# A change to a kernel

A Trainium2 kernel in raw Bass. Each change is traced through the code before it is run; then its result is given, and at the end why.

## The inputs

From the reference program:

~~~python
D_MODEL = 1024
BATCH = 1
SEQ = 512
DEPTH = 1
HEAD_DIM = 64
N_DIFF_HEADS = 4
DIFF_V_DIM = 2 * HEAD_DIM
N_SB_HEADS = 8
DIFF_QK_WIDTH = N_DIFF_HEADS * 2 * HEAD_DIM
DIFF_V_WIDTH = N_DIFF_HEADS * DIFF_V_DIM
SB_WIDTH = N_SB_HEADS * HEAD_DIM
MIX_WIDTH = DIFF_V_WIDTH + SB_WIDTH
QKV_WIDTH = 2 * DIFF_QK_WIDTH + DIFF_V_WIDTH + 3 * SB_WIDTH
QKV_SPLITS = (DIFF_QK_WIDTH, 2 * DIFF_QK_WIDTH, 2 * DIFF_QK_WIDTH + DIFF_V_WIDTH,
              2 * DIFF_QK_WIDTH + DIFF_V_WIDTH + SB_WIDTH,
              2 * DIFF_QK_WIDTH + DIFF_V_WIDTH + 2 * SB_WIDTH)
D_FF = 2816
CONV_WIDTH = 3
N_BUCKETS = 32
MAX_DISTANCE = 128
Q_BLOCK = 128
RMS_EPS = 1e-6
GRID_W = 64
CTX_LEN = 256
N_Q_HEADS = 8
N_KV_HEADS = 2
GROUP = N_Q_HEADS // N_KV_HEADS
WINDOW = 128
BLOCK = 128
ROPE_THETA = 10000.0
N_FOURIER_GROUPS = 4
FOURIER_GROUP_CH = 128
FOURIER_W = N_FOURIER_GROUPS * FOURIER_GROUP_CH
Q_W = N_Q_HEADS * HEAD_DIM
KV_W = N_KV_HEADS * HEAD_DIM
EPS = 1e-6
NEG = -1e30
def setup_inputs(seed=0):
    out = dict(first_inputs(seed))
    for name, value in second_inputs(seed + 1).items():
        if name != "x":
            out[name + "_2"] = value
    return out
def setup_inputs(seed=0):
    import zlib
    import numpy as np
    out = dict(_drawn_inputs(seed))
    spreads = {}
    factors = {'lambda_q1': 3.856,
     'lambda_k1': 2.799,
     'lambda_q2': 23.482,
     'conv_b': 6.78,
     'ctx_2': 3.563,
     'b_mod_2': 6.204,
     'g_pre1_2': 6.377,
     'g_post1_2': 6.934,
     'g_pre2_2': 4.413,
     'g_post2_2': 6.575,
     'sink_2': 8.0,
     'conv_b_2': 42.199}
    for name, (base, spread) in spreads.items():
        noise = np.random.default_rng([zlib.crc32(name.encode()), seed]).standard_normal(out[name].shape)
        drawn = base * np.exp(spread * noise) if base else spread * noise
        out[name] = __import__('jax').numpy.asarray(drawn.astype(out[name].dtype))
    for name, factor in factors.items():
        out[name] = (out[name] * factor).astype(out[name].dtype)
    return out
~~~

## The kernel

This version passes the check below. Parts that the changes do not touch are left out, as marked.

~~~python
import math
import numpy as np
import concourse.bass as bass
from concourse import mybir
T = 512
D = 1024
NF = 22
EPS = 1e-6
LAM_INIT = 0.2
NEG = -1e30
ZCAP = 320.0
SBNEG = -1e5
# ... lines 13 to 24 left out
_CC = [("ident", 128), ("ones", 128), ("tri", 128), ("blk", 128), ("sbmask", 512), ("mlow", 128), ("mhigh", 128),
       ("perm", 128), ("cc", 128), ("sc", 128)]
CCOL = {}
_at = 0
for _n, _w in _CC:
    CCOL[_n] = (_at, _at + _w)
# ... lines 31 to 33 left out
AHEAD = 5
_FIRST = ["sq0", "sk0", "dq0", "dk0", "sv0", "sv1", "sv2", "sv3", "sq1", "sk1", "dv0", "dv1", "dv2", "dv3", "dq1",
          "dk1", "sq2", "sk2", "dq2", "dk2", "sq3", "sk3", "dq3", "dk3"]
_STREAM = [("w_oa", 4), ("w_ob", 4), ("w_up", 44), ("w_down", 22), ("w_k2", 1), ("w_q2", 3), ("w_v2", 1), ("w_q3", 1), ("w_f2", 4), ("w_g2", 16), ("w_dft", 2),
           ("w_p", 8), ("w_out2", 8), ("w_up2", 44), ("w_down2", 22)]
CH = {n: i for i, n in enumerate(_FIRST)}
_at = len(_FIRST)
for _n, _w in _STREAM:
    CH[_n] = _at
    _at += _w
NCHUNK = _at
def build(nc, a, out):
# ... lines 46 to 49 left out
    for name, size in [("H", 32768), ("A", 49152), ("M", 32768), ("X", 16384), ("W", 40960), ("P", 12288),
# ... lines 51 to 54 left out
    def at(name, region, off, shape, dt=f32):
        return nc.alloc_sbuf_tensor_at(name, shape, dt, offset=R[region] + off).ap()
# ... lines 57 to 71 left out
    cchi = at("cchi", "A", 47104, [128, 256], f32r)
    cclo = at("cclo", "A", 48128, [128, 256], f32r)
    identb = at("identb", "K", kk + 4096, [128, 128], bf16)
    mlowb = at("mlowb", "K", kk + 4352, [128, 128], bf16)
    mhighb = at("mhighb", "K", kk + 4608, [128, 128], bf16)
# ... lines 77 to 92 left out
    G_a, G_b, G_c, G_d, G_r, G_s = (at(n, "G", 2048 * i, [128, T])
                                    for i, n in enumerate(("G_a", "G_b", "G_c", "G_d", "G_r", "G_s")))
    G_abcd = (G_a, G_b, G_c, G_d)
    onehot = at("onehot", "M", 0, [33, 640])
    tbl = at("tbl", "M", 2560, [33, 4, 128])
    onehotr = at("onehotr", "E", 0, [33, 640], f32r)
    tblhi = at("tblhi", "E", 2560, [33, 4, 128], f32r)
    tbllo = at("tbllo", "A", 40960, [33, 4, 128], f32r)
    brow = at("brow", "M", 4608, [128, 4, 640])
    VS = at("VS", "A", 0, [128, 4, T])
    VD = at("VD", "A", 8192, [128, 4, T])
    QK = {f"{n}{j}": at(f"{n}_{j}", "A", 16384 + 4096 * i + 2048 * j, [128, T])
          for i, n in enumerate(("sq", "sk", "dq", "dk")) for j in range(2)}
    BW = at("BW", "A", 32768, [128, 4, 512])
    DL = [at(f"DL{i}", "A", 40960 + 4096 * i, [128, 2, 512]) for i in range(2)]
# ... lines 108 to 110 left out
    r1 = at("r1", "E", 6144, [128, T])
    macc4 = at("macc4", "E", 0, [128, 4, 512])
    mix_at = {4: ("M", 0, 2048), 5: ("M", 4096, 6144), 0: ("M", 8192, 10240), 6: ("M", 12288, 14336),
              1: ("M", 16384, 18432), 2: ("M", 20480, 22528), 7: ("A", 16384, 20480), 3: ("A", 24576, 28672)}
    MIX = {k: (at(f"mix{k}hi", r, hi, [128, T], f32r), at(f"mix{k}lo", r, lo, [128, T], f32r))
           for k, (r, hi, lo) in mix_at.items()}
    Z = [at(f"Z{i}", "M", 24576 + 4096 * i, [128, 2, T]) for i in range(2)]
    L0 = at("L0", "X", 0, [128, 2, 512])
    L1 = at("L1", "X", 4096, [128, 2, 384])
    L2 = at("L2", "X", 7168, [128, 2, 256])
    L3 = [at(f"L3{i}", "X", 9216 + 1024 * i, [128, 2, 128]) for i in range(2)]
    lhi = [at("L0hi", "G", 0, [128, 2, 512], f32r), at("L1hi", "G", 4096, [128, 2, 384], f32r),
           at("L2hi", "G", 7168, [128, 2, 256], f32r),
           [at(f"L3{i}hi", "G", 9216 + 1024 * i, [128, 2, 128], f32r) for i in range(2)]]
    llo = [at("L0lo", "X", 0, [128, 2, 512], f32r), at("L1lo", "X", 4096, [128, 2, 384], f32r),
           at("L2lo", "X", 7168, [128, 2, 256], f32r),
           [at(f"L3{i}lo", "X", 9216 + 1024 * i, [128, 2, 128], f32r) for i in range(2)]]
    trir = at("trir", "G", 11264, [128, 128], f32r)
    onesr = at("onesr", "G", 11776, [128, 128], f32r)
    sbr = at("sbr", "X", 11264, [128, T])
    sbt = at("sbt", "X", 13312, [128, T])
    Y_A = at("Y_A", "A", 0, [128, 8, T])
    Y_M = at("Y_M", "M", 0, [128, 8, T])
    PART_O = at("PART_O", "H", 0, [128, 8, T])
    ACTV = at("ACTV", "A", 0, [128, NF, T])
    C = [at(f"C{i}", "M", 2048 * i, [128, T]) for i in range(4)]
    sacc = at("sacc", "M", 6144, [128, T])
    d_at = [("M", 8192), ("M", 12288), ("H", 0), ("H", 4096)]
    Dhi = [at(f"Dhi{i}", *d_at[i], [128, T], f32r) for i in range(4)]
    Dlo = [at(f"Dlo{i}", d_at[i][0], d_at[i][1] + 2048, [128, T], f32r) for i in range(4)]
    Xc = at("Xc", "M", 8192, [128, 8, 256])
    HChi = at("HChi", "M", 16384, [128, 8, 256], f32r)
    HClo = at("HClo", "M", 24576, [128, 8, 256], f32r)
    sq_m = [at(f"sq_m{i}", "M", 2048 * i, [128, T]) for i in range(15)]
    n_v = [[G_a, G_b, sq_m[3]], [G_a, G_b, sq_m[14]]]
    N_PE = 6
    v_pe = [sq_m[8 + c][:, 0:256] for c in range(N_PE)]
    sq_p = [G_s, G_b, G_a, G_c, G_d, sq_m[0], sq_m[1], sq_m[2]]
    sq_s = [at(f"sq_s{i}", "A", 32768 + 2048 * i, [128, T]) for i in range(8)]
    sq_a = [G_c, G_d, sq_m[0], sq_m[1], sq_m[4], sq_m[5], sq_m[6], sq_m[7]]
    sq_b = [G_c, G_d, *sq_m[8:14]]
    Q2 = at("Q2", "A", 0, [128, 4, T])
    K2 = at("K2", "A", 8192, [128, T])
    V2 = at("V2", "A", 10240, [128, 4, 128])
# ... lines 155 to 160 stand in the diff
    Ft = at("Ft", "A", 14336, [128, 4, T])
    Fs = at("Fs", "A", 22528, [128, 4, T])
    dftlo = [at(f"dftlo{i}", "P", 4096 * i, [128, 1024], f32r) for i in range(2)]
    AThi = at("AThi", "A", 30720, [128, 4, T], f32r)
# ... lines 165 to 171 stand in the diff
    PB = [[at("PB00", "E", 0, [128, 640]), at("PB01", "E", 2560, [128, 640])],
          [at("PB10", "E", 5120, [128, 640]), at("PB11", "K", kk + 1024, [128, 640])]]
    PT2 = at("PT2", "G", 0, [128, 2, 2, 640])
    ABhi = at("ABhi", "H", 0, [128, 4, 4, 256], f32r)
    ABlo = at("ABlo", "H", 16384, [128, 4, 4, 256], f32r)
    FOhi = at("FOhi", "A", 14336, [128, 4, T], f32r)
    FOlo = at("FOlo", "A", 22528, [128, 4, T], f32r)
    MGhi = at("MGhi", "H", 0, [128, 8, T], f32r)
    MGlo = at("MGlo", "H", 16384, [128, 8, T], f32r)
    mt = [(at("mt0", "G", 3072, [128, T]), at("mt1", "G", 5120, [128, T])),
          (at("mt2", "G", 7168, [128, T]), at("mt3", "G", 9216, [128, T]))]
    PS = nc.alloc_psum_tensor("PS", [128, 8, T], f32).ap()
    class Events(dict):
        def __missing__(self, name):
            self[name] = nc.alloc_semaphore(name)
            return self[name]
    q = Events()
    RS = {n: i + 1 for i, n in enumerate(("x", "p0a", "p0b", "s", "ctx", "p1a", "n0a", "p1b", "n0b", "p2a", "p2b", "n1a", "n1b",
                                          "p3a", "p3b"))}
    STAT = {n: i + 1 for i, n in enumerate(("x", "p0a", "p0b", "s", "p1a", "p1b", "p2a", "p2b", "p3a", "p3b"))}
    HALF = {"a": slice(0, 256), "b": slice(256, 512)}
    FULL = slice(0, T)
    SQ_BANK = {(0, "a"): 6, (0, "b"): 4, (1, "a"): 6, (1, "b"): 6}
    DN_ORDER = (6, 7, 0, 1, 2, 3, 4, 5)
    PY = {0: 0, 1: 10, 2: 25, 3: 35}
    SQ = {0: 0, 1: 10, 2: 26, 3: 36}
    PA = {0: 0, 1: 9, 2: 23, 3: 32}
    XN = {0: 0, 1: 16, 2: 32, 3: 48}
    def nth(h):
        return 8 if h == "b" else 0
    def source(i):
        if i < len(_FIRST):
            return a["w_" + _FIRST[i][:2]][int(_FIRST[i][2])]
        name = [n for n, _ in _STREAM if CH[n] <= i][-1]
        n = i - CH[name]
        if name == "w_p":
            return a["w_pf" if n % 2 else "w_pa"][n // 2]
        if name in ("w_k2", "w_v2"):
            return a["w_kv2"][int(name == "w_v2")]
        if name == "w_q3":
# ... lines 212 to 223 left out
    def load_to(e, state, n):
        while state[0] < min(n, NCHUNK):
            i = state[0]
            if i >= NS:
                e.wait_ge(q["w_done"], i - NS + 1)
            if CH["w_oa"] <= i < CH["w_up"]:
                dst, src = raw[i % NS].rearrange("p (o c) -> p o c", o=2), source_o(i)
                e.dma_start(dst[:, :, 0:384], src[0]).then_inc(q[f"raw_o{i % NS}"], 16)
                e.dma_start(dst[:, :, 384:512], src[1]).then_inc(q[f"raw{i % NS}"], 16)
                state[0] += 1
                continue
            if i < 4:
                e.dma_start(raw[i][:, 512:1024], source(i)[:, 512:1024]).then_inc(q[f"raw{i}"], 16)
                state[0] += 1
                continue
            e.dma_start(raw[i % NS], source(i)).then_inc(q[f"raw{i % NS}"], 16)
            state[0] += 1
# ... lines 241 to 290 left out
    def products(e, o, lhs, rhs, first, last, own=False):
# ... lines 292 to 318 left out
    QK_NTH = {n: i + 1 for i, n in enumerate(["sq0", "sk0", "dq0", "dk0"] + [n for n in UNITS if n[1] != "v"])}
    V_NTH = {n: i + 1 for i, n in enumerate([n for n in UNITS if n[1] == "v"])}
# ... lines 321 to 323 left out
    for t, n in enumerate(HALVES):
        for p, m in enumerate(((n + 1) // 2, n // 2)):
# ... lines 326 to 340 left out
    O_PRIOR = [max([p for p in range(o) if O_BANK[p] == b], default=None) for o, b in enumerate(O_BANK)]
# ... lines 342 to 366 left out
    HN = {h: n for n, h in enumerate(HEADS)}
    def a_geom(p):
        qb, j = p // 4, p % 4
        k0, k1 = max(qb - 1, 0), min(qb + 1, 3)
        return qb, j, k0, k1 - k0 + 1
# ... lines 372 to 378 left out
    def sync_program(e):
        ld = [0]
        def const(name, dst, lo, hi):
            e.dma_start(dst, a["consts"][:, lo:hi]).then_inc(q["l_ones" if name == "ones" else "l_masks"], 16)
# ... lines 383 to 385 left out
            e.dma_start(raw[i][:, 0:512], source(i)[:, 0:512]).then_inc(q[f"raw_o{i}"], 16)
        for i in range(1, 4):
            e.dma_start(X[:, 2 * i:2 * i + 2, :], a["x"][:, 2 * i:2 * i + 2, :]).then_inc(q[f"l_x{i}"], 16)
            load_to(e, ld, i)
        load_to(e, ld, 4)
        e.dma_start(vec[:, ng:NV], a["vec"][:, ng:NV]).then_inc(q["l_vec"], 16)
        const("ones", ones, *CCOL["ones"])
        e.dma_start(onehot, a["onehot"]).then_inc(q["l_onehot"], 16)
        load_to(e, ld, 5)
        const("ident", ident, *CCOL["ident"])
        const("tri", tri, *CCOL["tri"])
        const("blk", blk, *CCOL["blk"])
        const("sbmask", sbmask, *CCOL["sbmask"])
        mod_load(e, 0)
        mod_load(e, 1)
        load_to(e, ld, 4 + NS)
        e.wait_ge(q["brow"], 5)
        e.dma_start(a["scratch"], brow).then_inc(q["l_brow"], 16)
        mod_load(e, 2)
        mod_load(e, 3)
        e.wait_ge(q["l_brow"], 16)
        win = bass.AP(tensor=a["scratch"].tensor, offset=127, ap=[[4 * 640 - 1, 128], [640, 4], [1, 512]])
        e.dma_start(BW, win).then_inc(q["l_brow"], 16)
        for t in range(len(HALVES)):
            load_to(e, ld, LEFT[t] + NS)
            for n in range(4, 16):
                if T_MOD_AT[n - 2] == t:
                    mod_load(e, n)
        load_to(e, ld, CH["w_oa"] + 1 + NS)
        e.wait_ge(q["sb_tri"], 16)
        e.wait_ge(q["mix"], HN["sb", 3] + 1)
        e.dma_start(X, a["x"]).then_inc(q["l_xback"], 16)
        load_to(e, ld, CH["w_up"] + NS)
        e.wait_ge(q["w_done"], CH["w_up"])
        e.dma_start(Xc, a["ctx"]).then_inc(q["l_xback"], 16)
        mod_load(e, 16)
        mod_load(e, 17)
        load_to(e, ld, CH["w_down"] + NS)
# ... lines 424 to 432 stand in the diff
        e.wait_ge(q["n_lo"], 16)
        e.dma_start(ropeC, a["rope"][:, 0, :]).then_inc(q["l_rope"], 16)
        e.dma_start(ropeS, a["rope"][:, 1, :]).then_inc(q["l_rope"], 16)
        load_to(e, ld, CH["w_p"] + NS)
        e.wait_ge(q["w_done"], CH["w_p"])
        mod_load(e, 40)
        mod_load(e, 41)
        for o, ns in enumerate(((42, 43), (44,), (45, 46), (47,))):
            load_to(e, ld, CH["w_out2"] + o + NS)
            for n in ns:
                mod_load(e, n)
        load_to(e, ld, NCHUNK)
        for c in range(0, 8, 2):
            e.wait_ge(q["x_new"], XN[3] + c + 2)
            e.dma_start(out[:, c:c + 2, HALF["a"]], X[:, c:c + 2, HALF["a"]]).then_inc(q["l_out"], 16)
        for c in (0, 2, 6, 4):
            if c < N_PE:
                e.wait_ge(q["x_out"], c + 2)
            else:
                e.wait_ge(q["x_new"], XN[3] + 8 + c - N_PE + 2)
            e.dma_start(out[:, c:c + 2, HALF["b"]], X[:, c:c + 2, HALF["b"]]).then_inc(q["l_out"], 16)
        e.wait_ge(q["l_out"], 128)
        e.nop().then_inc(q["end"], 1)
    def tensor_program(e):
        def acc_columns(g, bank, at):
            e.wait_ge(q["mod_acc"], MOD_OPS[4 * g + 4])
            for n in range(4):
                for v in range(mod_vectors(g)):
                    last = e.matmul(PS[:, bank, at + 2 * n + v:at + 2 * n + v + 128], mod_sum(g, v)[:, 128 * n:128 * n + 128],
                                    ones, start=True, stop=True)
            last.then_inc(q["mcol"], 1)
        e.wait_ge(q["warm"], 1)
        for _ in range(5):
            e.matmul(PS[:, 7, 0:384], G_r[:, 0:128], G_r[:, 0:384], start=True, stop=True)
        for k in range(0, 4, 2):
            for j in range(4):
                if k == 0:
                    e.wait_ge(q["w_lo_first"], j + 1)
# ... lines 471 to 568 left out
        def d_scores(s):
            h, qb = d_geom(s)
            n = 128 * (qb + 1)
# ... lines 572 to 574 left out
            for m in range(2):
                p = slice(64 * m, 64 * m + 64)
                last = e.matmul(PS[:, b + m, 0:n], QK[f"dq{h % 2}"][p, 128 * qb:128 * qb + 128],
# ... lines 578 to 587 left out
        def d_values(s):
            h, qb = d_geom(s)
# ... lines 590 to 593 left out
            elif qb == 3:
                e.wait_ge(q["head_v"], HN["d", h - 1] + 1)
            for i in range(qb + 1):
                last = e.matmul(PS[:, 5, 128 * qb:128 * qb + 128], VD[:, i, 128 * h:128 * h + 128],
                                DT[:, 128 * i:128 * i + 128], start=i == 0, stop=i == qb)
# ... lines 599 to 741 left out
        def down(layer, i0, bank_free):
# ... lines 743 to 751 left out
            for h in "ab":
                for i, o in enumerate(DN_ORDER):
# ... lines 754 to 776 left out
        def group_half_a(layer, cs, sq):
            for k in range(8):
                e.wait_ge(q["n_lo"], 16 * layer + k + 1)
                for j, c in enumerate(cs):
# ... lines 781 to 783 left out
                             k == 7)
                if k == 5:
                    e.wait_ge(q["r_ln"], RS[f"p{layer + 1}b"])
                if layer == 0 and k in (5, 6):
                    squares_sum(layer, "b", 2 * k - 10, sq)
                    squares_sum(layer, "b", 2 * k - 9, sq)
                if layer == 1 and k == 5:
                    for c in range(8):
                        squares_sum(layer, "b", c, sq)
            if layer == 0:
                for c in range(4, 8):
                    squares_sum(layer, "b", c, sq)
        def group_half_b(layer, cs):
            for k in range(5):
                e.wait_ge(q["n_lo"], 16 * layer + 8 + k + 1)
                for j, c in enumerate(cs):
                    products(e, PS[:, j, HALF["b"]], wtile(c, k), (Hhi[:, k, HALF["b"]], Hlo[:, k, HALF["b"]]), k == 0,
                             False)
            for j, c in enumerate(cs):
                for k in range(5, 8):
                    if j == 0:
                        e.wait_ge(q["n_lo"], 16 * layer + 8 + k + 1)
                    last = products(e, PS[:, j, HALF["b"]], wtile(c, k), (Hhi[:, k, HALF["b"]], Hlo[:, k, HALF["b"]]),
                                    False, k == 7)
                last.then_inc(q["w_done"], 1)
        cK, cV = CH["w_k2"], CH["w_v2"]
        e.wait_ge(q["p_y"], PY[1] + 9)
        acc_columns(4, 7, 0)
        acc_columns(5, 7, 8)
        e.wait_ge(q["r_ln"], RS["p1a"])
        for c in range(8):
            squares_sum(0, "a", c, sq_a)
        for g in range(6, 10):
            acc_columns(g, 7, 8 * (g - 4))
        cs = [cK, CH["w_q2"], CH["w_q2"] + 1, CH["w_q2"] + 2]
        e.wait_ge(q["r_ln"], RS["n0a"])
        e.wait_ge(q["p_y"], PY[1] + 15)
        post_stat(PA[1] + 14, 4, HALF["b"])
# ... lines 822 to 835 stand in the diff
                last = e.transpose(PS[:, 4, 128 * i:128 * i + 128], VT[:, 128 * i:128 * i + 128], ident)
            last.then_inc(q["v2_mm"], 1)
# ... lines 838 to 849 stand in the diff
            if i == 0:
                if n == 0:
                    e.wait_ge(q["mod"], 5)
                elif n <= 4:
                    e.wait_ge(q["f_fold"], 2 * n)
                else:
                    e.wait_ge(q["g_ev"], n - 4)
            chunk_product(e, CH["w_f2"] + n, hx, 7, range(4 * i, 4 * i + 4))
            half[0] += 1
# ... lines 859 to 865 stand in the diff
                e.wait_ge(q["v2_ev"], 3)
            else:
                e.wait_ge(q["a_e"], 3 * (p - 1) + 2)
# ... lines 869 to 886 stand in the diff
            e.wait_ge(q["a_n"], 2 * p + 2)
# ... lines 888 to 894 stand in the diff
                for i in range(n):
                    o = 640 * h + 128 * i
                    last = e.transpose(tp[:, o:o + 128], PB[p % 2][h][:, 128 * i:128 * i + 128], ident)
            last.then_inc(q["a_tr"], 1)
        def a_values(v):
            qb, j, k0, nl = a_geom(2 * v)
# ... lines 901 to 915 stand in the diff
            if t % 2 and t >= 3:
# ... lines 917 to 924 stand in the diff
                fill()
        e.wait_ge(q["bm_cc"], 4)
        for n in range(16):
            g, st = n // 4, n % 4
            if n < 4:
                e.wait_ge(q["a_e"], 47)
            else:
                e.wait_ge(q["ab_lo"], n - 3)
            e.wait_ge(q["f_lo"], g + 1)
            products(e, PS[:, n % 4, 0:256], (Fhi[:, g, 128 * st:128 * st + 128], Flo[:, g, 128 * st:128 * st + 128]),
                     (cchi, cclo), True, True).then_inc(q["ab_mm"], 1)
        for c in range(2):
            e.wait_ge(q["w_lo"], CH["w_dft"] + c + 1)
        for g in range(4):
            if g < 2:
                e.wait_ge(q["a_pt"], 16)
            else:
                e.wait_ge(q["fo_lo"], g - 1)
            for r in range(2):
                for i in range(4):
                    trig, s = i // 2, i % 2
                    st = 2 * r + s
                    e.wait_ge(q["ab_lo"], 4 * g + st + 1)
                    x = (ABhi[:, g, st, 128 * trig:128 * trig + 128], ABlo[:, g, st, 128 * trig:128 * trig + 128])
                    w = (parity_first(whi[(CH["w_dft"] + trig) % NS])[:, s, r, :], parity_first(dftlo[trig])[:, s, r, :])
                    last = products(e, PS[:, 4 + g % 2, 256 * r:256 * r + 256], x, w, i == 0, i == 3)
                    if g == 3 and r and s:
                        last.then_inc(q["w_done"], 1)
            if g < 3:
                last.then_inc(q["fo_mm"], 1)
        for o in range(8):
            b, h = 2 * (o % 3), o % 2
            ca, cf = CH["w_p"] + o // 2 * 2, CH["w_p"] + o // 2 * 2 + 1
            if o < 3:
                e.wait_ge(*[(q["ab_lo"], 14), (q["ab_lo"], 16), (q["fo_lo"], 4)][o])
            else:
                e.wait_ge(q["mg_ab"], 2 * (o - 2))
            e.wait_ge(q["a_olo"], 8)
# ... lines 963 to 1032 left out
    def scalar_program(e):
        hs = [0]
        def split_to(n):
            hi_to(e, hs, n)
# ... lines 1037 to 1200 left out
        for n, (o, h) in enumerate(O_LAST):
            cols = HALF[h] if h else FULL
            if h != "b":
                split_to(CH["w_ob"] + min(o // 2, 2) + AHEAD)
# ... lines 1205 to 1259 left out
        for n in range(2 * NF):
            if n in (0, 1):
                split_to(CH["w_up"] + n + 7)
            elif n >= 4:
                split_to(CH["w_up"] + n + AHEAD)
# ... lines 1265 to 1274 left out
        def down(layer, i0):
            ln_exp(e)
            prep_hi(layer, i0, 2)
            for f in range(NF - 2):
                if f + 3 < NF:
                    prep_hi(layer, i0, f + 3)
                split_to(i0 + f + AHEAD)
            split_to(i0 + NF - 2 + AHEAD)
            post = 2 * layer + 1
            for h in "ab":
                for i, o in enumerate(DN_ORDER):
# ... lines 1286 to 1319 left out
        split_to(CH["w_q3"])
# ... lines 1321 to 1326 left out
        act(KC, PS[:, 6, 256:512], ACT.Copy, "kvc_ev")
        e.wait_ge(q["kvc_mm"], 2)
        act(VCt, PS[:, 5, 0:256], ACT.Copy, "kvc_ev")
        e.wait_ge(q["w_done"], CH["w_k2"] + 1)
        act(K2, PS[:, 0, :], ACT.Copy, "qk2_ev")
        for j in range(3):
            e.wait_ge(q["w_done"], CH["w_q2"] + j + 1)
            act(Q2[:, j, :], PS[:, 1 + j, :], ACT.Copy, "qk2_ev")
        split_to(CH["w_f2"])
        e.wait_ge(q["w_done"], CH["w_q3"])
        act(VT, PS[:, 4, :], ACT.Copy, "v2_ev")
        split_to(CH["w_q3"] + AHEAD)
        e.wait_ge(q["w_done"], CH["w_f2"])
        act(Q2[:, 3, :], PS[:, 6, :], ACT.Copy, "qk2_ev")
        e.wait_ge(q["v2_mm"], 1)
        act(V2, PS[:, 4, :].rearrange("p (a b) -> p a b", a=4), ACT.Copy, "v2_ev")
        e.wait_ge(q["v2_mm"], 2)
        act(VC, PS[:, 0, 0:256].rearrange("p (a b) -> p a b", a=2), ACT.Copy, "v2_ev")
        half = [0]
        def fill():
# ... lines 1347 to 1349 left out
                return
            split_to(CH["w_f2"] + n + AHEAD)
            e.wait_ge(q["w_done"], CH["w_f2"] + n + 1)
            if n < 4:
                act(Ft[:, n, 256:512], PS[:, 7, 256:512], ACT.Copy, "f_t")
            if 1 <= n <= 4:
                e.wait_ge(q["f_fold"], 2 * n)
                act(Fhi[:, n - 1, :], Fs[:, n - 1, :], ACT.Copy, "f_hi")
            if n >= 4:
                if n == 4:
                    e.wait_ge(q["bm_cc"], 3)
                    e.wait_ge(q["rp"], 15)
                if n == 18:
                    e.wait_ge(q["bm_cc"], 4)
                act(GT[:, n - 4, :], PS[:, 7, :], ACT.Copy, "g_ev")
        def a_exps(p):
            n = 128 * (a_geom(p)[3] + 2)
            flat = [PS[:, 2 * h:2 * h + 2, :].rearrange("p a b -> p (a b)") for h in range(2)]
            e.wait_ge(q["a_st"], 5 * p + 3)
            if p >= 2:
                e.wait_ge(q["a_tr"], p - 1)
            for h in range(2):
                act(PB[p % 2][h][:, 0:n], flat[h][:, 0:n], ACT.Exp, "a_e", bias=anm[:, p % 2, h:h + 1],
                    scale=0.125, accum_out=asum[:, p % 2, h:h + 1])
            act(ask[:, p % 2, :], ask[:, p % 2, :], ACT.Exp, "a_e")
        def a_turned(p):
            n = 128 * (a_geom(p)[3] + 2)
            tp = PS[:, 4:7, :].rearrange("p a b -> p (a b)")[:, 0:1280].rearrange("p (a b) -> p a b", a=2)
            e.wait_ge(q["a_tr"], p + 1)
            if p >= 2:
                e.wait_ge(q["a_pv"], p // 2)
            act(PT2[:, :, p % 2, 0:n], tp[:, :, 0:n], ACT.Copy, "a_pt")
        def a_out(v):
            qb, j, k0, nl = a_geom(2 * v)
            e.wait_ge(q["a_pv"], v + 1)
            act(AThi[:, j:j + 2, 128 * qb:128 * qb + 128], PS[:, 6, 256:512].rearrange("p (a b) -> p a b", a=2), ACT.Copy,
                "a_ohi")
        fill()
# ... lines 1388 to 1394 stand in the diff
            if t < 16:
                a_exps(t)
            for _ in range(A_FILL[t][0] if t < 18 else 0):
                fill()
            if 0 <= t - 1 < 16:
                a_turned(t - 1)
            for _ in range(A_FILL[t][1] if t < 18 else 0):
                fill()
        for n in range(16):
            e.wait_ge(q["ab_mm"], n + 1)
            if n == 0:
                e.wait_ge(q["w_done"], CH["w_dft"])
            act(ABhi[:, n // 4, n % 4, :], PS[:, n % 4, 0:256], ACT.Copy, "ab_hi")
        split_to(CH["w_dft"] + AHEAD)
        for g in range(4):
            e.wait_ge(q["fo_mm"], g + 1) if g < 3 else e.wait_ge(q["w_done"], CH["w_p"])
            act(by_parity(FOhi[:, g, :]), PS[:, 4 + g % 2, :].rearrange("p (r m) -> p r m", r=2), ACT.Copy, "fo_hi")
        split_to(CH["w_p"] + AHEAD - 1)
        for o in range(8):
            if o % 2 == 0:
                split_to(CH["w_p"] + o + AHEAD)
            for i in (o, 8 + o):
                e.wait_ge(q["g_ev"], i + 1)
                act(GT[:, i, :], GT[:, i, :], ACT.Sigmoid, "sig")
            if o % 2 and o < 7:
                split_to(CH["w_p"] + o + 1 + AHEAD)
            e.wait_ge(q["mg_v"], o + 1)
            if o == 0:
                e.wait_ge(q["w_done"], CH["w_p"])
            act(MGhi[:, o, :], mt[o % 2][0], ACT.Copy, "mg_hi")
        split_to(CH["w_out2"] + AHEAD)
        for o in range(6):
            if o == 0:
                e.wait_ge(q["mg_lo"], 8)
            split_to(CH["w_out2"] + o + AHEAD)
            e.wait_ge(q["w_done"], CH["w_out2"] + o + 1)
            post_chunk(2, o, o, OUT_BANK[o], FULL, o - 2 if o >= 3 else 0)
        ln_exp(e)
# ... lines 1433 to 1461 left out
        split_to(CH["w_up2"] + 4 + AHEAD - 1)
        for n in range(2 * NF):
            f = n // 2
            if n >= 4:
                split_to(CH["w_up2"] + n + AHEAD)
# ... lines 1467 to 1481 left out
    def vector_program(e):
        ls = [0]
        def split_to(n):
            lo_to(e, ls, n)
        def tt(o, x, y, op, sem):
            return e.tensor_tensor(o, x, y, op).then_inc(q[sem], 1)
# ... lines 1488 to 1493 left out
        def first_lo(i):
            e.wait_ge(q["w_hi_first"], i + 1)
            tt(wlo[i][:, 0:512], raw[i][:, 0:512], whi[i][:, 0:512].bitcast(f32), ALU.subtract, "w_lo_first")
# ... lines 1497 to 1510 left out
        tt(lprod, vc("lam", n=2), vc("lam", 2, n=2), ALU.mult, "setup")
# ... lines 1512 to 1518 left out
        tt(tbllo, tbl, tblhi.bitcast(f32), ALU.subtract, "tbl_lo")
        e.wait_ge(q["setup_act"], 2)
        tt(lamc, lexp[:, 0:1], lexp[:, 1:2], ALU.subtract, "setup")
# ... lines 1522 to 1524 left out
        def qk_out(u):
# ... lines 1526 to 1533 left out
            tt(QK[f"{n[:2]}{j % 2}"], PS[:, bank, :], r1, ALU.mult, "qk_ev")
# ... lines 1535 to 1550 left out
        def sb_log_lo(s):
# ... lines 1552 to 1554 left out
            tt(lo, lbuf(j, kb), hi.bitcast(f32), ALU.subtract, "sb_lo")
# ... lines 1556 to 1560 left out
        def d_logits(s):
            h, qb = d_geom(s)
            n, b, l = 128 * (qb + 1), PAIR["d", s][0], DL[s % 2]
# ... lines 1564 to 1572 left out
        def d_weights(s):
# ... lines 1574 to 1578 left out
            tt(drl[:, g, 0:1], drs[:, g, 1:2], lamc, ALU.mult, "d_ch")
# ... lines 1580 to 1586 left out
        def head_lo(head, v):
            hi, lo = MIX[4 + head[1] if head[0] == "sb" else head[1]]
            e.wait_ge(q["mix_hi"], HN[head] + 1)
            tt(lo, v, hi.bitcast(f32), ALU.subtract, "mix")
# ... lines 1591 to 1610 left out
        def mod_add(g, bank, at):
            v = mod_vectors(g)
            e.wait_ge(q["mcol"], g + 1)
            tt(MOD[:, 4 * g:4 * g + 4, 0:v], PS[:, bank, at:at + 8].rearrange("p (j e) -> p j e", e=2)[:, :, 0:v],
               vc("bmod", 4 * g, n=4).unsqueeze(2).to_broadcast([128, 4, v]), ALU.add, "mod")
        def mod_adds(g, h, bank):
            e.wait_ge(q["mcol"], h)
            tt(MOD[:, 4 * g:4 * h, 0], PS[:, bank, 0:8 * (h - g)].rearrange("p (j e) -> p j e", e=2)[:, :, 0],
# ... lines 1619 to 1666 left out
        def post_sum(layer, n, m, i, cols, sq=None):
# ... lines 1668 to 1670 left out
            tt(G_s[:, cols], G_s[:, cols], (sq or G_abcd[i % 2])[:, cols], ALU.add, "p_acc")
        def residual(layer, h, c, gains, at=None):
# ... lines 1673 to 1678 left out
            tt(v, (Y_M if layer == 2 else Y_A)[:, c, cols], G_r[:, cols], ALU.mult, "p_v")
            e.wait_ge(q["p_v"], n + 1)
            stt(X[:, c, cols], v, gains[:, c:c + 1], X[:, c, cols], ALU.mult, ALU.add, "x_new")
        for n, (o, h) in enumerate(O_LAST):
            cols = HALF[h] if h else FULL
            if h != "b":
                split_to(CH["w_ob"] + min(o // 2, 2) + AHEAD)
# ... lines 1686 to 1689 left out
            tt(Y_A[:, o, cols], PS[:, o % 5, cols], PART_O[:, o, cols], ALU.add, "p_y")
# ... lines 1691 to 1712 left out
        for c in range(1, 8):
# ... lines 1714 to 1717 left out
            tt(sq_s[0], sq_s[0], sq_s[c], ALU.add, "s_acc")
# ... lines 1719 to 1722 left out
        def prep_lo(layer, f):
            e.wait_ge(q["dd_hi"], NF * layer + f + 1)
            tt(Dlo[f % 4], ACTV[:, f, :], Dhi[f % 4].bitcast(f32), ALU.subtract, "dd_lo")
        def up1_second(n):
# ... lines 1727 to 1733 left out
            if is_val:
                e.wait_ge(q["up_g"], f + 1)
                e.wait_ge(q["up_c"], 2 * n + 2)
                tt(ACTV[:, f, :], C[(n - 1) % 4], C[n % 4], ALU.mult, "up_act")
        e.wait_ge(q["r"], RS["s"])
        for n in range(2 * NF):
            if n in (1, 2):
                split_to(CH["w_up"] + n + 6)
            elif n >= 4:
                split_to(CH["w_up"] + n + AHEAD)
# ... lines 1744 to 1748 left out
            tt(G_abcd[n % 2], PS[:, n % 6, :], G_s, ALU.mult, "up_u")
# ... lines 1750 to 1752 left out
        def down(layer, i0):
            prep_lo(layer, 2)
            for f in range(NF - 2):
# ... lines 1756 to 1759 left out
                split_to(i0 + f + AHEAD)
            split_to(i0 + NF - 2 + AHEAD)
            def first_b():
                o = DN_ORDER[0]
                e.wait_ge(q["dn_o"], 15 * layer + 9)
                ts(Y_A[:, o, HALF["b"]], PS[:, o, HALF["b"]], 1.0, 1.0, ALU.mult, ALU.mult, "p_yb")
            for i in range(1, 8):
                post_sum(2 * layer + 1, i, i, i, HALF["a"])
                if layer == 0 and i == 1:
                    first_b()
            if layer:
                first_b()
        def down_sums_b(layer, i0, i1):
            for i in range(i0, i1):
                post_sum(2 * layer + 1, 8 + i, 7 + i, i, HALF["b"], sq_p[i])
        down(0, CH["w_down"])
        def normed(layer, h, gains, shift):
            cols, n = HALF[h], 16 * layer + nth(h)
            e.wait_ge(q["r"], RS[f"n{layer}{h}"])
            for c in range(10):
                if c < 8:
                    if c >= 3:
                        e.wait_ge(q["n_lo"], n + c - 2)
                    elif c == 0:
                        e.wait_ge(q["x_new"], XN[layer + 1] + nth(h) + 8)
                        e.wait_ge(q["gains"], 2 if layer == 0 else 4)
                    stt(n_v[layer][c % 3][:, cols], X[:, c, cols], gains[:, c:c + 1], G_r[:, cols], ALU.mult, ALU.mult, "n_v")
                if c > 1:
                    e.wait_ge(q["n_hi"], n + c - 1)
                    stt(Hlo[:, c - 2, cols], n_v[layer][(c - 2) % 3][:, cols], shift(c - 2), Hhi[:, c - 2, cols].bitcast(f32),
                        ALU.add, ALU.subtract, "n_lo")
        down_sums_b(0, 1, 3)
        for c in range(8):
            residual(1, "a", c, vc("g_post2", n=8))
        down_sums_b(0, 3, 8)
        split_to(CH["w_v2"])
        normed(0, "a", G1, lambda c: MOD[:, c, 0:1])
        for c in range(8):
# ... lines 1798 to 1826 stand in the diff
            tt(Fs[:, n, 0:256], PS[:, 7, 0:256], Ft[:, n, 256:512], ALU.add, "f_fold")
            tt(Fs[:, n, 256:512], PS[:, 7, 0:256], Ft[:, n, 256:512], ALU.subtract, "f_fold")
        def fill():
            n, i = half[0] // 2, half[0] % 2
            half[0] += 1
            if i == 0:
                return
            if 0 < n < 4:
                fold(n)
            split_to(CH["w_f2"] + n + AHEAD)
            if 2 <= n <= 5:
                e.wait_ge(q["f_hi"], n - 1)
                tt(Flo[:, n - 2, :], Fs[:, n - 2, :], Fhi[:, n - 2, :].bitcast(f32), ALU.subtract, "f_lo")
        def a_stats(p):
            qb, j, k0, nl = a_geom(p)
            n, i = 128 * (nl + 2), p % 2
            flat = PS[:, 0:4, :].rearrange("p (a b) c -> p a (b c)", a=2)
            sink = vc("sink", n=8).rearrange("p (e j) -> p j e", e=2)[:, j, :]
            nsk = nsink.rearrange("p (e j) -> p j e", e=2)[:, j, :]
            e.wait_ge(q["a_qk"], 2 * p + 2)
            e.tensor_reduce(amx[:, i, :], flat[:, :, 0:n], AX.X, ALU.max, negate=True).then_inc(q["a_st"], 1)
            e.wait_ge(q["a_st"], 5 * p + 1)
            if p >= 2:
                e.wait_ge(q["a_e"], 3 * (p - 2) + 3)
            stt(anm[:, i, :], amx[:, i, :], 0.125, nsk, ALU.mult, ALU.min, "a_st")
            e.wait_ge(q["a_st"], 5 * p + 2)
            tt(ask[:, i, :], anm[:, i, :], sink, ALU.add, "a_st")
        def a_scaled(p):
            n, i = 128 * (a_geom(p)[3] + 2), p % 2
            e.wait_ge(q["a_e"], 3 * p + 3)
            tt(atot[:, i, :], asum[:, i, :], ask[:, i, :], ALU.add, "a_st")
            e.wait_ge(q["a_st"], 5 * p + 4)
            e.reciprocal(arc[:, i, :], atot[:, i, :]).then_inc(q["a_st"], 1)
            e.wait_ge(q["a_st"], 5 * p + 5)
            for h in range(2):
                x = PB[i][h][:, 0:n]
                ts(x, x, arc[:, i, h:h + 1], 1.0, ALU.mult, ALU.mult, "a_n")
        def a_out_lo(v):
            qb, j, k0, nl = a_geom(2 * v)
            cols = slice(128 * qb, 128 * qb + 128)
            e.wait_ge(q["a_ohi"], v + 1)
# ... lines 1868 to 1874 stand in the diff
            if t == 3:
                e.wait_ge(q["const_hi"], 3)
# ... lines 1877 to 1884 stand in the diff
                fill()
            if t < 16:
                a_scaled(t)
            for _ in range(A_FILL[t][1] if t < 18 else 0):
                fill()
        for n in range(16):
            e.wait_ge(q["ab_hi"], n + 1)
            if n == 0:
                e.wait_ge(q["w_done"], CH["w_dft"])
            tt(ABlo[:, n // 4, n % 4, :], PS[:, n % 4, 0:256], ABhi[:, n // 4, n % 4, :].bitcast(f32), ALU.subtract,
               "ab_lo")
        split_to(CH["w_dft"] + AHEAD)
        for g in range(4):
            e.wait_ge(q["fo_hi"], g + 1)
            tt(by_parity(FOlo[:, g, :]), PS[:, 4 + g % 2, :].rearrange("p (r m) -> p r m", r=2),
               by_parity(FOhi[:, g, :]).bitcast(f32), ALU.subtract, "fo_lo")
        split_to(CH["w_p"] + AHEAD - 1)
        for o in range(8):
            b, h = 2 * (o % 3), o % 2
            u, v = mt[o % 2]
            if o < 7:
                split_to(CH["w_p"] + (o + AHEAD if o % 2 == 0 else o + 1 + AHEAD))
            e.wait_ge(q["sig"], 2 * o + 2)
            if h == 0:
                e.wait_ge(q["p_mm"], o + 1)
            else:
                e.wait_ge(q["w_done"], CH["w_p"] + o)
            if o >= 2:
                e.wait_ge(q["mg_lo"], o - 1)
            tt(u, PS[:, b, :], GT[:, o, :], ALU.mult, "mg_ab")
            if h == 0:
                e.wait_ge(q["p_mm"], o + 2)
            else:
                e.wait_ge(q["w_done"], CH["w_p"] + o + 1)
            tt(v, PS[:, b + 1, :], GT[:, 8 + o, :], ALU.mult, "mg_ab")
            e.wait_ge(q["mg_ab"], 2 * o + 2)
            tt(u, u, v, ALU.add, "mg_v")
            e.wait_ge(q["mg_hi"], o + 1)
            tt(MGlo[:, o, :], u, MGhi[:, o, :].bitcast(f32), ALU.subtract, "mg_lo")
        for o in range(6):
            mod_part((4, 3, 3, 2, 2, 2)[o])
            split_to(CH["w_out2"] + o + AHEAD)
# ... lines 1927 to 1944 left out
        tt(P2, MOD[:, 40:48, 0], vc("h_post2", n=8), ALU.mult, "gains")
        def up2_second(n):
# ... lines 1947 to 1953 left out
            else:
                e.wait_ge(q["up2_s"], f + 1)
                e.wait_ge(q["w_done"], CH["w_up2"] + n + 1)
                tt(ACTV[:, f, :], src, dst, ALU.mult, "up2_act")
        split_to(CH["w_up2"] + 4 + AHEAD - 1)
        for n in range(2 * NF):
            if n >= 4:
                split_to(CH["w_up2"] + n + AHEAD)
# ... lines 1962 to 2013 left out
def _shapes_only():
# ... lines 2015 to 2017 left out
    def put(name, v):
        c[:, CCOL[name][0]:CCOL[name][1]] = v
# ... lines 2020 to 2030 left out
    put("perm", (i[:, None] == src[None, :]))
# ... lines 2032 to 2047 left out
    rope = np.zeros((128, 2, 512), np.float32)
    for p in range(128):
        pos = row if p % 64 < 32 else col
        ang = (pos * inv[p % 16]).astype(np.float32)
        rope[p, 0] = np.cos(ang)
        rope[p, 1] = np.sin(ang) * (-1.0 if p % 32 < 16 else 1.0)
# ... lines 2054 to 2056 left out
    return c, onehot, rope, np.ascontiguousarray(dft)
def kernel(**inputs):
# ... lines 2059 to 2096 left out
    consts, onehot, rope, dft = _shapes_only()
# ... lines 2098 to 2103 left out
    arrays = {
        "vec": vec, "consts": consts, "onehot": onehot, "rope": rope,
# ... lines 2106 to 2112 left out
        "w_f2": by_out(win[:, 768:1280]), "w_g2": by_out(win[:, 1280:3328]), "w_dft": dft,
# ... lines 2114 to 2128 left out
~~~

## The check

Each version is built for the chip and then run in the instruction-level simulator with its race detector on. The run must end, and the outputs must be finite and agree with the reference within bounds. A version can fail by a data race, a semaphore race, a deadlock, NaN or inf, wrong values, a read of memory that it has not written, or a refusal by the build. The simulator fills memory that was never written with NaN and refuses most reads of bytes that still belong to an earlier tile.

## Change 1, to the kernel above

~~~diff
--- before.py
+++ after.py
@@ -155,6 +155,7 @@
     VT = at("VT", "M", 0, [128, T])
     VCt = at("VCt", "M", 2048, [128, 256])
     KC = at("KC", "A", 12288, [128, 256])
+    KK = at("KK", "A", 8192, [128, 2048])
     VC = at("VC", "A", 13312, [128, 2, 128])
     Fhi = at("Fhi", "A", 14336, [128, 4, T], f32r)
     Flo = at("Flo", "A", 22528, [128, 4, T], f32r)
@@ -165,7 +166,6 @@
     ATlo = at("ATlo", "A", 38912, [128, 4, T], f32r)
     ropeC = at("ropeC", "G", 8192, [128, T])
     ropeS = at("ropeS", "G", 10240, [128, T])
-    permc = at("permc", "M", 28672, [128, 128])
     bmf = at("bmf", "M", 29184, [128, 2, 128])
     ccs = at("ccs", "M", 31744, [128, 256])
     GT = at("GT", "M", 0, [128, 16, T])
@@ -424,9 +424,8 @@
         for n in range(18, 40):
             load_to(e, ld, CH["w_down"] + D_MOD_AT[n - 2] + NS)
             mod_load(e, n)
-        load_to(e, ld, CH["w_f2"])
+        load_to(e, ld, CH["w_q3"])
         e.wait_ge(q["kvc_mm"], 2)
-        e.dma_start(permc, a["consts"][:, CCOL["perm"][0]:CCOL["perm"][1]]).then_inc(q["l_c2"], 16)
         e.dma_start(bmf, a["consts"][:, CCOL["mlow"][0]:CCOL["mhigh"][1]].rearrange("p (a b) -> p a b", a=2)
                     ).then_inc(q["l_c2"], 16)
         e.dma_start(ccs, a["consts"][:, CCOL["cc"][0]:CCOL["sc"][1]]).then_inc(q["l_c2"], 16)
@@ -822,14 +821,6 @@
         group_half_a(0, cs, sq_a)
         context_product(cV, 5, HALF["a"])
         group_half_b(0, cs)
-        def rope(i, x):
-            e.wait_ge(q["qk2_ev"], i + 1)
-            if i:
-                e.wait_ge(q["rp"], 3 * (i - 1) + 1)
-            else:
-                e.wait_ge(q["l_c2"], 48)
-                e.wait_ge(q["kvc_ev"], 2)
-            e.matmul(PS[:, 5, :], permc, x, start=True, stop=True).then_inc(q["rp_mm"], 1)
         def v_turn():
             e.wait_ge(q["v2_ev"], 1)
             for i in range(4):
@@ -838,12 +829,10 @@
             for i in range(2):
                 last = e.transpose(PS[:, 0, 128 * i:128 * i + 128], VCt[:, 128 * i:128 * i + 128], ident)
             last.then_inc(q["v2_mm"], 1)
-        e.wait_ge(q["kvc_ev"], 1)
+        e.wait_ge(q["kvc_ev"], 2)
         chunk_product(e, cV, hx, 4)
-        rope(0, K2)
         e.wait_ge(q["r_ln"], RS["n0b"])
         chunk_product(e, CH["w_q3"], hx, 6)
-        rope(1, Q2[:, 0, :])
         half = [0]
         def fill():
             n, i = half[0] // 2, half[0] % 2
@@ -859,7 +848,9 @@
         def a_scores(p):
             qb, j, k0, nl = a_geom(p)
             flat = [PS[:, 2 * h:2 * h + 2, :].rearrange("p a b -> p (a b)") for h in range(2)]
-            masks = [(0, mlowb)] * (qb > 0) + [(128 * (nl - 1), mhighb)] * (qb < 3)
+            masks = [(0, mlowb)] * (qb > 0) + [(128 if nl == 2 else 512, mhighb)] * (qb < 3)
+            seg = 1024 - 128 * k0
+            own_and_context = KK[:, 128 * k0:128 * k0 + 2 * seg].rearrange("p (a b) -> p a b", a=2)[:, :, 0:256]
             if p == 0:
                 e.wait_ge(q["bm_cc"], 3)
                 e.wait_ge(q["qk2_ev"], 4)
@@ -869,18 +860,16 @@
             e.wait_ge(q["rp"], 3 * j + 6)
             qq = [Q2[64 * h:64 * h + 64, j, 128 * qb:128 * qb + 128] for h in range(2)]
             for h in range(2):
-                e.matmul(flat[h][:, 0:128 * nl], qq[h], K2[64 * h:64 * h + 64, 128 * k0:128 * (k0 + nl)],
+                e.matmul(flat[h][:, 0:512].rearrange("p (a b) -> p a b", a=2), qq[h], own_and_context[64 * h:64 * h + 64],
                          start=True, stop=False)
+            if nl == 3:
+                for h in range(2):
+                    e.matmul(flat[h][:, 512:640], qq[h], K2[64 * h:64 * h + 64, 128 * (k0 + 2):128 * (k0 + 3)],
+                             start=True, stop=False)
             for h in range(2):
-                for i, (o, m) in enumerate(masks):
-                    e.matmul(flat[h][:, o:o + 128], identb, m, start=False,
-                             stop=i == len(masks) - 1)
-            for c0, c1 in [(0, 256)] if nl == 2 else [(0, 128), (128, 256)]:
-                for h in range(2):
-                    last = e.matmul(flat[h][:, 128 * nl + c0:128 * nl + c1], qq[h], KC[64 * h:64 * h + 64, c0:c1],
-                                    start=True, stop=True)
-                    if c1 == 256:
-                        last.then_inc(q["a_qk"], 1)
+                for o, m in masks:
+                    last = e.matmul(flat[h][:, o:o + 128], identb, m, start=False, stop=True)
+                last.then_inc(q["a_qk"], 1)
         def a_turn(p):
             n = a_geom(p)[3] + 2
             tp = PS[:, 4:7, :].rearrange("p a b -> p (a b)")
@@ -888,7 +877,8 @@
             if p:
                 e.wait_ge(q["a_pt"], p)
             else:
-                e.wait_ge(q["rp"], 13)
+                e.wait_ge(q["kvc_ev"], 2)
+                e.wait_ge(q["qk2_ev"], 5)
             if p >= 2 and p % 2 == 0:
                 e.wait_ge(q["a_olo"], p // 2)
             for h in range(2):
@@ -901,15 +891,13 @@
             e.wait_ge(q["a_pt"], 2 * v + 2)
             for i in range(nl + 2):
                 for h in range(2):
-                    w = V2[:, k0 + i, 64 * h:64 * h + 64] if i < nl else VC[:, i - nl, 64 * h:64 * h + 64]
+                    w = VC[:, i - 2, 64 * h:64 * h + 64] if i in (2, 3) else V2[:, k0 + min(i, 2), 64 * h:64 * h + 64]
                     last = e.matmul(PS[64 * h:64 * h + 64, 6, 256:512], w, PT2[:, h, :, 128 * i:128 * i + 128],
                                     start=i == 0, stop=i == nl + 1, skip_group_check=True)
             last.then_inc(q["a_pv"], 1)
         fill()
         v_turn()
-        rope(2, Q2[:, 1, :])
         fill()
-        rope(3, Q2[:, 2, :])
         for t in range(18):
             if t < 16:
                 a_scores(t)
@@ -917,8 +905,6 @@
                 a_values((t - 3) // 2)
             for _ in range(A_FILL[t][0]):
                 fill()
-            if t == 0:
-                rope(4, Q2[:, 3, :])
             if 0 <= t - 1 < 16:
                 a_turn(t - 1)
             for _ in range(A_FILL[t][1]):
@@ -1388,7 +1374,7 @@
         fill()
         for t in range(19):
             if t == 3:
-                e.wait_ge(q["l_c2"], 48)
+                e.wait_ge(q["l_c2"], 32)
                 act(cchi, ccs, ACT.Copy, "const_hi")
             if t % 2 and 3 <= t < 18:
                 a_out((t - 3) // 2)
@@ -1798,29 +1784,33 @@
             residual(1, "b", c, vc("g_post2", n=8))
         split_to(CH["w_q3"])
         normed(0, "b", G1, lambda c: MOD[:, c, 0:1])
-        e.wait_ge(q["l_c2"], 48)
+        e.wait_ge(q["l_c2"], 32)
         ts(mlowb, bmf[:, 0, :], 1.0, 1.0, ALU.mult, ALU.mult, "bm_cc")
         ts(mhighb, bmf[:, 1, :], 1.0, 1.0, ALU.mult, ALU.mult, "bm_cc")
         ts(identb, ident, 1.0, 1.0, ALU.mult, ALU.mult, "bm_cc")
         def rope(i, x):
-            e.wait_ge(q["rp_mm"], i + 1)
+            e.wait_ge(q["qk2_ev"], i + 1)
             if i == 0:
                 e.wait_ge(q["l_rope"], 32)
             else:
                 e.wait_ge(q["rp"], 3 * i)
-            tt(G_b, PS[:, 5, :], ropeS, ALU.mult, "rp")
+            e.stream_shuffle(G_b, x, [p ^ 16 for p in range(32)]).then_inc(q["rp_turn"], 1)
+            e.wait_ge(q["rp_turn"], i + 1)
             tt(x, x, ropeC, ALU.mult, "rp")
+            tt(G_b, G_b, ropeS, ALU.mult, "rp")
             e.wait_ge(q["rp"], 3 * i + 2)
             tt(x, x, G_b, ALU.add, "rp")
+        rope(0, K2)
+        rope(1, Q2[:, 0, :])
         split_to(CH["w_f2"])
-        rope(0, K2)
         mod_adds(4, 10, 7)
         e.wait_ge(q["mod"], 5)
         tt(P1, MOD[:, 16:24, 0], vc("h_post1", n=8), ALU.mult, "gains")
         stt(G2, MOD[:, 32:40, 0], 1.0, vc("h_pre2", n=8), ALU.add, ALU.mult, "gains")
-        split_to(CH["w_q3"] + AHEAD)
-        rope(1, Q2[:, 0, :])
-        rope(2, Q2[:, 1, :])
+        for i in range(2, 5):
+            rope(i, Q2[:, i - 1, :])
+            if i < 4:
+                split_to(CH["w_f2"] + i - 1)
         half = [0]
         def fold(n):
             e.wait_ge(q["f_t"], n + 1)
@@ -1868,7 +1858,6 @@
             tt(ATlo[:, j:j + 2, cols], PS[:, 6, 256:512].rearrange("p (a b) -> p a b", a=2),
                AThi[:, j:j + 2, cols].bitcast(f32), ALU.subtract, "a_olo")
         fold(0)
-        rope(3, Q2[:, 2, :])
         fill()
         fill()
         for t in range(19):
@@ -1877,8 +1866,6 @@
                 tt(cclo, ccs, cchi.bitcast(f32), ALU.subtract, "bm_cc")
             if t < 16:
                 a_stats(t)
-            if t == 0:
-                rope(4, Q2[:, 3, :])
             if t % 2 and 3 <= t < 18:
                 a_out_lo((t - 3) // 2)
             for _ in range(A_FILL[t][0] if t < 18 else 0):
~~~

### Trace

1. Hunks in order.
- `KK`: a new name at A 8192, [128,2048] fp32, bytes 8192 to 16384.
- `permc` (M 28672) and its DMA are removed; `l_c2` ends at 32. Sync `load_to` stops at `w_q3`, not `w_f2`.
- Tensor `rope` is removed (bank 5, `rp_mm`); the `kvc_ev` wait before the bank 4 product rises to 2.
- `a_scores`: moving operand from `KK`, new column layout in banks 0 to 3, masks last, `a_qk` on the masks.
- `a_turn(0)`: waits `kvc_ev` 2 and `qk2_ev` 5 in place of `rp` 13.
- `a_values`: new block index into `V2`, `VC`.
- Scalar and vector `l_c2` waits become 32.
- Vector `rope`: `stream_shuffle` into `G_b`, new semaphore `rp_turn`; all five calls move ahead of `fold(0)`; `split_to` is rearranged.

2. Does `KK` address the right bytes? Element 0 is `K2` (A 8192); element 1024 is byte 12288, `KC`. The slice runs from 128·k0 over 2·seg elements, second half starting at 128·k0+seg = 1024. k0=0: ends at 2048; k0=1: 1920; k0=2: 1792. All lie inside the row, and the later step (1024, 896, 768) stays within a partition. The reads are key blocks k0, k0+1 and `KC[0:256]`. No instruction writes under the name `KK`; ScalarE writes the bytes as `K2` and `KC`, both fp32, and the vector rope rewrites `K2`. The kernel is raw Bass at fixed addresses with no tile slots, and `at` places `KK` over the bytes of `K2` and `KC`. Ordering: `rp` ≥ 3j+6 ≥ 6 covers rope(0) (`rp` 3); `kvc_ev` 2, waited earlier on TensorE, covers `KC`. The bytes are written before the first read.

3. Score layout by hand. qb=0 (p 0 to 3): k0=0, nl=2; columns are block 0, block 1, context 256:512; `mhighb` at 128 falls on block 1. qb=1: k0=0, nl=3; `mlowb` at 0, block 2 at 512:640, `mhighb` at 512. qb=2: k0=1, block 3 at 512. qb=3: k0=2, nl=2, only `mlowb` at 0 on block 2. Readers take `0:128*(nl+2)`, 512 or 640 columns, all written. `masks` is never empty, so `last` is bound per head and `a_qk` rises by 2 per p, matching `2 * p + 2`.

4. PSUM bits. The 512-column matmul fills bank 2h exactly with `start=True`; the 512:640 matmul starts bank 2h+1. The Trainium skill, "PSUM — Partial Sum Buffer", says a first matmul clears bits only in the bank holding its output, so bank 2h keeps its bits and both masks accumulate. The same page warns about different row tiles writing one bank: h=0 writes banks 0 and 1, h=1 banks 2 and 3, and the mask matmuls use the full array. One oddity: for qb=2... both masks carry `stop=True`, yet they land in different banks (column 0 and column 512) for qb 1 and 2, and qb 0 and 3 have one mask. Each bank therefore sees one start and one stop.

5. `a_values`: nl=2 runs i 0 to 3: `V2[k0]`, `V2[k0+1]`, `VC[0]`, `VC[1]`. nl=3 adds i=4: `V2[k0+2]`, at most index 3. This agrees with step 3.

6. Rope values. `ropeS` is negative for `p % 32 < 16`, so partner p^16 within each 32 partitions fits the rotation; the construction of the old `perm` is left out. The list has 32 entries, both operands are fp32 SBUF starting at partition 0, and the shuffle covers 128 partitions with one 32-way pattern.

7. Rope ordering on VectorE. Shuffle i reads x after `qk2_ev` i+1 (counts: `K2` 1, `Q2[0..2]` 2 to 4, `Q2[3]` 5) and overwrites `G_b` after `rp` 3i, the previous add. `rp_turn` i+1 precedes the in-place multiply of x and the read of `G_b`. The add waits 3i+2. `rp` still ends at 15. For i=0, the last uses of `G_b` are as `n_v[0][1]` in `normed(0,"b")`: vector reads end with `n_lo` 16, and `l_rope` 32 follows the sync wait `n_lo` 16; ScalarE reads precede `n_hi`, which those `n_lo` steps waited on. `G_b` (G 2048 to 4096) overlaps `PT2`; `a_turned(0)` writes `PT2` after `a_tr` 1, after `a_n` 2 from `a_scaled(0)`. ScalarE also waits `rp` 15 at fill n=4, but the surer chain is `a_n`: vector issues it after rope(4), whose add completes earlier on the FIFO queue of that engine.

8. Removed waits. Tensor rope carried `qk2_ev`, `l_c2`, `kvc_ev` 2 and `rp`. Bank 0 in `v_turn` needs `K2` evacuated: `v2_ev` 1 comes later on ScalarE than `qk2_ev` 4. Banks 0 to 3 at p=0: `qk2_ev` 4 and `v2_ev` 3. Banks 4 to 6 at `a_turn(0)`: bank 4 by `v2_ev` 3, bank 5 by `kvc_ev` 2, bank 6 by `qk2_ev` 5. Masks: `bm_cc` 3. `l_c2` is waited only at its full 32.

9. Can the reordering close a cycle? Offsets from cK = `w_k2`: q2 +1..+3, v2 +4, q3 +5, f2 +6. Region W is 40960 bytes; the value of NS and the bodies of `hi_to`, `lo_to`, `chunk_product` are left out. Sync: `load_to(w_q3)` loads chunks below cK+5, then blocks on `kvc_mm` 2 and `n_lo` 16; chunk q3 loads only after the rope DMAs. `kvc_mm` 2 comes from `context_product(cV, ...)`, needing chunk cK+4, loaded. Before `normed(0,"b")` vector splits to `w_q3`; ScalarE splits to `w_q3` too, and `load_to` and the splits use the same bound. The earlier loop may already load further, which only helps. `n_lo` 16 is reachable.

10. Vector then runs rope 0 and 1 (`qk2_ev` 2, from `group_half_b`), `split_to(w_f2)` gives the low part of q3, which ScalarE splits after `qk2_ev` 4. TensorE runs cV, q3, then fill half 0, waiting `mod` 5 and chunk f2. Vector: `mod_adds`, rope(2), `split_to(f2+1)` needs the high part of f2, from ScalarE `split_to(w_q3+AHEAD)` = f2+4, issued after `w_done` `w_q3`. rope(3), `split_to(f2+2)`, rope(4) needs `qk2_ev` 5, after `w_done` `w_f2`, from the q3 product. None of these needs later vector work, unless the high split of f2+2, f2+3 waits on a low part from several chunks earlier, already issued.

11. Low parts afterwards. The old code had reached f2+4 (exclusive); the new reaches f2+2. `fold(0)` needs `f_t` 1, chunk f2 only. The second vector `fill` (n=0, i=1) splits to f2+5. TensorE needs chunk f2+2 at its fifth half, well after. From there the counts equal the old schedule. ScalarE's fill n=0 splits to f2+5 before `f_t` 1; a slot wait there rests on `w_done` of older chunks, which does not involve the delayed low parts unless the ring is under three slots.

12. Weighing. No printed line gives a race, a cycle or a wrong index. The riskiest new access is the strided read through `KK`, closed by `e.wait_ge(q["rp"], 3 * j + 6)` and `e.wait_ge(q["kvc_ev"], 2)`. Residual risks: the checker treating `KK` as never written under its own name, builder limits on `stream_shuffle`, and the hidden split helpers. The version is expected to pass.

Verdict before the run: it passes the check (chance of passing: 66 in 100).

### Result

The version read memory that it had not written, or went out of bounds.

~~~text
RuntimeError: Attempt to read data for sbuf tensor KK_198 (id: 155) accessed memory that's potentially conflicting with
  - K2_193 (line 56, 
~~~

## Trying a fix

The message, cut after `(line 56,`, says that a read through `KK_198` (id 155) meets bytes of `K2_193`; line 56 is the printed `nc.alloc_sbuf_tensor_at` helper, shared by every `at` call. ScalarE and the vector rope write bytes 8192 to 10240 of A as `K2`, and ScalarE writes 12288 to 13312 as `KC`. The added `KK = at(...)` is a third allocation that nothing writes, yet the matmuls read `own_and_context` through it. Step 2 matched the bytes and step 12 listed this as residual. The repair must make writer and reader one tensor, for `KC` too. Views in the present order would still enclose foreign `V2` and run over `Ft`. Swapping `K2` and `V2` makes `K2`, `KC` and `VC` contiguous from 10240 to 14336, so one 1024-element `KK` holds them with second halves at 512.

~~~diff
--- before.py
+++ after.py
@@ -151,11 +151,11 @@
     sq_b = [G_c, G_d, *sq_m[8:14]]
     Q2 = at("Q2", "A", 0, [128, 4, T])
-    K2 = at("K2", "A", 8192, [128, T])
-    V2 = at("V2", "A", 10240, [128, 4, 128])
+    V2 = at("V2", "A", 8192, [128, 4, 128])
+    KK = at("KK", "A", 10240, [128, 1024])
+    K2 = KK[:, 0:512]
     VT = at("VT", "M", 0, [128, T])
     VCt = at("VCt", "M", 2048, [128, 256])
-    KC = at("KC", "A", 12288, [128, 256])
-    KK = at("KK", "A", 8192, [128, 2048])
-    VC = at("VC", "A", 13312, [128, 2, 128])
+    KC = KK[:, 512:768]
+    VC = KK[:, 768:1024].rearrange("p (a b) -> p a b", a=2)
     Fhi = at("Fhi", "A", 14336, [128, 4, T], f32r)
     Flo = at("Flo", "A", 22528, [128, 4, T], f32r)
@@ -850,5 +850,5 @@
             flat = [PS[:, 2 * h:2 * h + 2, :].rearrange("p a b -> p (a b)") for h in range(2)]
             masks = [(0, mlowb)] * (qb > 0) + [(128 if nl == 2 else 512, mhighb)] * (qb < 3)
-            seg = 1024 - 128 * k0
+            seg = 512 - 128 * k0
             own_and_context = KK[:, 128 * k0:128 * k0 + 2 * seg].rearrange("p (a b) -> p a b", a=2)[:, :, 0:256]
             if p == 0:
~~~

All reads and writes of these keys now name `KK`. For k0 of 0, 1 and 2 the slice ends at 1024, 896 and 768, and each half holds at least 256 elements, so the indices fit. `V2` keeps its size, and `Y_A` is last read there before either tensor is written. The new risk is an ordering in a left-out line that rests on the old places. The shuffle ran before this read likely, but score values, later waits and split order remain unproved. Chance of passing: 77 in 100.

The patched version passed the check.

The run confirms that sharing one tensor satisfies the check; the patched version was not run on a chip. Operand values and waits stay the same, so the patch quiets the check without altering the computation. The change is kept whole. Swapping `K2` and `V2` and making `VC` a view were not tested alone, so their need is unproven. The printed lines show no other read through a tensor that nothing writes.

## Why change 1 failed

The rule comes from the check's description: most reads are refused where the bytes still belong to an earlier tile, and fixed addresses are no exception. Semaphores do not transfer that ownership. Before the change, the score matmuls read `K2` and `KC` under the names that wrote them. By the code only the checker objects: the waits on `rp` ≥ 3j+6 and `kvc_ev` 2 put the right bytes there first.

The trace in hindsight. Step 2 found the fact, "No instruction writes under the name `KK`", then dismissed it: "raw Bass at fixed addresses with no tile slots". The check says "an earlier tile" and does not limit that to pool tiles, and `at` makes a separate tensor per name. Step 12 listed this as a residual risk; it holds on every schedule and should have set the forecast.

Step 7's "surer chain" rests on queue order: no wait along it asks for `rp` 15, the count of rope(4)'s add, which reads `G_b`, but `a_n` is raised by later instructions of the same engine, after that add completes. Step 7 also follows the wrong write: with n = 512, `a_turned(0)` writes G 0 to 2048 and 5120 to 7168 and misses `G_b`; `a_turned(1)`, writing G 2560 to 4608, is the first to touch it. Its other half, G 7680 to 9728, also reaches `ropeC` (G 8192), which rope(4) reads and which the step does not name. The patched version keeps those lines and passed, so the run shows no fault there. The addresses and columns in steps 2, 3 and 5 recount correctly for the version traced.

To carry over. When a change adds a new `at` name over bytes that other tensors own and reads through it, find a write of the bytes read, under that same tensor, before the first read, with no write under another name in between; for most reads, correct addresses and semaphores do not satisfy the simulator. In SBUF, most combined reads of two buffers need both to be slices of the one tensor.
